# A change to a kernel

A Trainium2 kernel in Tile. Each change is traced through the code before it is run; then its result is given, and at the end why.

## The inputs

From the reference program:

~~~python
D_MODEL = 1024
BATCH = 1
SEQ = 2048
DEPTH = 1
CHUNK = 64
D_MIX = D_MODEL
M_WIDTH = D_MIX // 2
M_HEADS = 4
M_HEAD_DIM = M_WIDTH // M_HEADS
M_CONV = 4
F_WIDTH = D_MIX // 4
F_HEADS = 4
F_HEAD_DIM = F_WIDTH // F_HEADS
Q_BLOCK = 128
C_WIDTH = D_MIX - M_WIDTH - F_WIDTH
C_GROUPS = 4
C_KERNEL = 31
RMS_EPS = 1e-6
LN_EPS = 1e-5
IN_WIDTHS = (M_WIDTH, M_WIDTH, M_WIDTH, M_WIDTH, M_WIDTH, M_HEADS, M_HEADS,
             F_WIDTH, F_WIDTH, F_WIDTH, F_WIDTH, F_HEADS,
             C_WIDTH, C_WIDTH, C_WIDTH)
D_IN = 5 * M_WIDTH + 2 * M_HEADS + 4 * F_WIDTH + F_HEADS + 3 * C_WIDTH
kernel_name = "hybrid_mlstm_fox_conformer_adaln"
_first_inputs = setup_inputs
_narrow_inputs = setup_inputs
~~~

The reference program's inputs, by name, type and shape:

~~~text
x: float32 [1, 2048, 1024]
c: float32 [1, 1024]
norm_g: float32 [1, 1024]
w_ada: float32 [1, 1024, 3072]
b_ada: float32 [1, 3072]
w_in: float32 [1, 1024, 4364]
b_in: float32 [1, 4364]
m_conv_w: float32 [1, 4, 1024]
m_conv_b: float32 [1, 1024]
m_hn_g: float32 [1, 512]
c_dw_w: float32 [1, 31, 256]
c_dw_b: float32 [1, 256]
c_ln_g: float32 [1, 256]
c_ln_b: float32 [1, 256]
w_out: float32 [1, 1024, 1024]
final_g: float32 [1024]
~~~

## The kernel

This version passes the check below. Parts that the changes do not touch are left out, as marked.

~~~python
from contextlib import ExitStack
import concourse.bass as bass
import concourse.tile as tile
from concourse import mybir
from concourse.masks import make_identity
from concourse._compat import with_exitstack
F32 = mybir.dt.float32
F32R = mybir.dt.float32r
AF = mybir.ActivationFunctionType
ALU = mybir.AluOpType
AX = mybir.AxisListType
PSUM = bass.MemoryType.PSUM
DRAM = bass.MemoryType.DRAM
P = 128
S = 2048
D = 1024
KT = D // P
DIN = 4364
TB = 512
NB = S // TB
NTT = TB // P
H = 4
# ... lines 23 to 25 left out
MQ, MK, MV, MO, MZ, MI = 0, 512, 1024, 1536, 2048, 2560
FQ, FK, FV, FZ, FF = 2568, 2824, 3080, 3336, 3592
CA, CG, CZ = 3596, 3852, 4108
R_C, R_NG, R_BADA, R_BQK, R_BMZ, R_BFQ, R_BFZ, R_BCA = 0, 8, 16, 40, 48, 52, 56, 58
R_HN, R_MCB, R_MCW, R_DWB, R_LNG, R_LNB, R_END = 64, 68, 76, 108, 110, 112, 114
# ... lines 31 to 51 left out
):
    nc = tc.nc
    v, s, g, pe, dma = nc.vector, nc.scalar, nc.gpsimd, nc.tensor, nc.sync
    def dram(ap, offset, pattern):
        return bass.AP(tensor=ap.tensor, offset=offset, ap=pattern)
    def rows(ap, offset, n):
        return dram(ap, offset, [[P, n], [1, P]])
    def bcast(ap, offset, n):
        return dram(ap, offset, [[0, P], [1, n]])
    const = ctx.enter_context(tc.tile_pool(name="const", bufs=1))
# ... lines 62 to 68 left out
    nb_d = scratch.tile([H, S], F32, name="nb_d")
    rr_d = scratch.tile([NB, H, TB], F32, name="rr_d")
    ir_d = scratch.tile([NB, H, TB], F32, name="ir_d")
    ident = const.tile([P, P], F32, name="ident")
    make_identity(nc, ident)
    one = const.tile([P, 1], F32, name="one")
    g.memset(one, 1.0)
    nhalf = const.tile([P, 8], F32, name="nhalf")
    g.memset(nhalf, -0.5)
    cols = const.tile([P, R_END], F32, name="cols")
    colsh = const.tile([P, R_END], F32, name="colsh")
    colse = const.tile([P, 2], F32, name="colse")
    dww = const.tile([P, 62], F32, name="dww")
    gs = const.tile([P, KT], F32, name="gs")
    shift = const.tile([P, KT], F32, name="shift")
    csil = const.tile([P, KT], F32, name="csil")
    halo_m = const.tile([P, 8, 3], F32, name="halo_m")
    halo_c = const.tile([P, 2, 30], F32, name="halo_c")
    mcar = const.tile([H, 1], F32, name="mcar")
    ncar = const.tile([H, 1], F32, name="ncar")
# ... lines 89 to 95 stand in the diff
    hpool = left1.enter_context(tc.tile_pool(name="hpool", bufs=1))
    xpool = left1.enter_context(tc.tile_pool(name="xpool", bufs=2))
    ps1 = ExitStack()
    psp = ps1.enter_context(tc.tile_pool(name="psp", bufs=3, space=PSUM))
# ... lines 100 to 109 stand in the diff
            xt = xpool.tile([P, D], F32, name=f"x{b}_{tt}", tag="x", bufs=4)
            dma.dma_start(xt, x[0, b * TB + tt * P : b * TB + (tt + 1) * P, :])
            s2 = xpool.tile([P, 2], F32, name=f"s2{b}_{tt}", tag="s2", bufs=4)
            for n in range(2):
                sq = xpool.tile([P, TB], F32, name=f"sq{b}_{tt}{n}", tag="hf", bufs=2)
                s.activation(sq, xt[:, n * TB : (n + 1) * TB], AF.Square, accum_out=s2[:, n : n + 1])
            ss = xpool.tile([P, 1], F32, name=f"ss{b}_{tt}", tag="ss", bufs=4)
            v.tensor_tensor(ss, s2[:, 0:1], s2[:, 1:2], op=ALU.add)
            v.tensor_scalar(ss, ss, 1.0 / D, RMS_EPS, op0=ALU.mult, op1=ALU.add)
            g.tensor_tensor(ss, ss, nhalf[:, 0:1], op=ALU.pow)
            v.tensor_scalar(xt, xt, ss, None, op0=ALU.mult)
            xts.append(xt)
        hi, lo = [], []
        for k in range(KT):
            if pre is not None:
                pre(k)
            pt = psx.tile([P, 512], F32, name=f"xT{b}_{k}", tag="x")
            for tt in range(NTT):
# ... lines 128 to 135 stand in the diff
            lo.append(hl)
        return hi, lo
    def split_unit(name, pieces):
        width = sum(n for _, n in pieces)
        whs, wls = [], []
        for hf in range(2):
            wr = wraw.tile([P, 4, 268], F32, name=f"wr_{name}_{hf}", tag="wr")
            o = 0
            for col, n in pieces:
                dma.dma_start(
                    wr[:, :, o : o + n],
                    dram(w_in, hf * 4 * P * DIN + col, [[DIN, P], [P * DIN, 4], [1, n]]),
                )
                o += n
# ... lines 150 to 156 stand in the diff
            wls.append(wl)
        return whs, wls
# ... lines 159 to 173 stand in the diff
        useq.append((f"f1{b}", [(FK, 256)]))
    upos = [0]
    uready = []
    backlog = []
    stages = []
    def prefetch():
# ... lines 180 to 191 stand in the diff
    early = [1] * 3 + [0] * 3
    def proj_psum(name):
        if early:
            if early.pop():
                return psm.tile([P, 512], F32, name=name, tag="m")
        return psp.tile([P, 512], F32, name=name, tag="p")
    def mm_cm(name, w, h, m):
        ps = proj_psum(f"pc_{name}")
        cs = slice(m * P, (m + 1) * P)
        n = 0
        for k in range(KT):
            wh, wl = w[0][k // 4][:, k % 4, cs], w[1][k // 4][:, k % 4, cs]
            for a, r in ((wh, h[0][k]), (wh, h[1][k]), (wl, h[0][k])):
                pe.matmul(ps, a, r, start=(n == 0), stop=(n == 3 * KT - 1))
                n += 1
        return ps
    def mm_tm(name, w, h, tt, width):
        ps = proj_psum(f"pt_{name}")
        cs = slice(tt * P, (tt + 1) * P)
        n = 0
        for k in range(KT):
            wh, wl = w[0][k // 4][:, k % 4, 0:width], w[1][k // 4][:, k % 4, 0:width]
            for a, r in ((h[0][k], wh), (h[0][k], wl), (h[1][k], wh)):
                pe.matmul(ps[:, 0:width], a[:, cs], r, start=(n == 0), stop=(n == 3 * KT - 1))
                n += 1
        return ps
    def unit_v(b, h):
# ... lines 219 to 227 stand in the diff
                ps[:, 256:268].rearrange("p (a e) -> p a e", e=4),
                btok[:, 256:268].rearrange("p (a e) -> p a e", e=4),
                op=ALU.add,
            )
            vv = vf.rearrange("p (a b e) -> p a b e", b=2, e=64)
            vo = vs.rearrange("p (a b e) -> p a b e", b=2, e=128)
            hi = [vo[:, :, 0, 0:64], vo[:, :, 1, 64:128]]
            lo = [vo[:, :, 0, 64:128], vo[:, :, 1, 0:64]]
            for i in range(2):
                s.copy(hi[i], vv[:, :, i, :])
                v.tensor_tensor(lo[i], vv[:, :, i, :], hi[i].bitcast(F32), op=ALU.subtract)
            g.dma_start(v_d[b * NTT + tt], vs)
        return G
    def gates(b, G):
        xg = G.rearrange("p t (a e) -> p t a e", e=32)[:, :, 1:3, 0:4]
        ab = mpool.tile([P, NTT, 2, 4], F32, name=f"ab{b}", tag="ab", bufs=1)
        v.tensor_scalar(ab, xg, -1.0, None, op0=ALU.mult)
        v.tensor_tensor(ab, ab, xg, op=ALU.max)
        s.activation(ab, ab, AF.Exp, scale=-1.0)
        s.activation(ab, ab, AF.Ln, bias=one)
        v.tensor_scalar(xg, xg, 0.0, None, op0=ALU.min)
        v.tensor_tensor(xg, xg, ab, op=ALU.subtract)
        pg = psx.tile([P, 512], F32, name=f"pg{b}", tag="x")
        for tt in range(NTT):
            pe.transpose(pg[0:96, tt * P : (tt + 1) * P], G[:, tt, :], ident)
# ... lines 253 to 259 stand in the diff
        v.tensor_tensor_scan(nbr, o4.to_broadcast([H, TB]), pg[64:68, :], ncar, ALU.mult, ALU.subtract)
        v.tensor_copy(ncar, nbr[:, TB - 1 : TB])
        dma.dma_start(nb_d[:, b * TB : (b + 1) * TB], nbr)
        ones_c = o4.to_broadcast([H, P])
        for cc in range(NTT):
            sl = slice(cc * P, (cc + 1) * P)
            v.tensor_tensor_scan(br[:, sl], ones_c, pg[32:36, sl], 0.0, ALU.mult, ALU.add)
        ar = T2[0:4, :]
        v.tensor_tensor(ar, pg[0:4, :], br, op=ALU.subtract)
        v.tensor_copy(mp[:, 0:1], mcar)
        for cc in range(NTT):
            sl = slice(cc * P, (cc + 1) * P)
            last = cc * P + P - 1
            v.tensor_tensor_scan(rr[:, sl], ones_c, ar[:, sl], mp[:, cc : cc + 1], ALU.mult, ALU.max)
            v.tensor_tensor(mp[:, cc + 1 : cc + 2], br[:, last : last + 1], rr[:, last : last + 1], op=ALU.add)
        v.tensor_copy(mcar, mp[:, 4:5])
        v.tensor_scalar(nl, rr[:, P - 1 : TB : P], -1.0, None, op0=ALU.mult)
        v.tensor_tensor(br, br, rr, op=ALU.add)
        s.activation(T2[64:68, :], br, AF.Exp, scale=-1.0)
        for cc in range(NTT):
            sl = slice(cc * P, (cc + 1) * P)
            s.activation(ir[:, sl], rr[:, sl], AF.Exp, bias=mp[:, cc : cc + 1], scale=-1.0)
            s.activation(T2[32:36, sl], ar[:, sl], AF.Exp, bias=nl[:, cc : cc + 1], scale=1.0)
        dma.dma_start(rr_d[b], rr)
        dma.dma_start(ir_d[b], ir)
        pg2 = psx.tile([P, 512], F32, name=f"pg2{b}", tag="x")
        for tt in range(NTT):
            pe.transpose(pg2[:, tt * 96 : (tt + 1) * 96], T2[:, tt * P : (tt + 1) * P], ident[0:96, 0:96])
        gc = mpool.tile([P, NTT, 96], F32, name=f"gc{b}", tag="gc", bufs=2)
        v.tensor_copy(gc, pg2[:, 0 : NTT * 96].rearrange("p (t e) -> p t e", e=96))
        return gc
    def unit_fqk(b, h, which):
        w = load_unit(f"f{which}{b}")
        dst = (q_d, k_d)[which]
        for m in range(2):
            ps = mm_cm(f"f{which}{b}_{m}", w, h, m)
            qf = cpool.tile([P, 542], F32, name=f"qf{which}{b}{m}", tag="c")[:, 0:TB]
            if which == 0:
# ... lines 298 to 305 stand in the diff
            g.dma_start(dst[m, 1, :, b * TB : (b + 1) * TB], lo)
    def silu2(name, ps, bcol, pool, tag, bufs):
        f = cpool.tile([P, 542], F32, name=f"f_{name}", tag="c")[:, 0:TB]
        s.activation(f, ps, AF.Identity, bias=cols[:, bcol : bcol + 1])
        t = cpool.tile([P, 542], F32, name=f"t_{name}", tag="c")[:, 0:TB]
        s.activation(t, ps, AF.Tanh, bias=colsh[:, bcol : bcol + 1], scale=0.5)
        o = pool.tile([P, 542], F32, name=f"o_{name}", tag=tag, bufs=bufs)[:, 0:TB]
        v.scalar_tensor_tensor(o, t, 1.0, f, op0=ALU.add, op1=ALU.mult)
        return o
# ... lines 315 to 326 stand in the diff
        g.dma_start(yt_lo[row : row + P, b * TB : (b + 1) * TB], lo)
    def units_conv(b, h):
        wa = load_unit(f"ca{b}")
        av = []
        for m in range(2):
            ps = mm_cm(f"ca{b}_{m}", wa, h, m)
            f = cpool.tile([P, 542], F32, name=f"ca{b}_{m}", tag="c")
            s.activation(f[:, 0:TB], ps, AF.Identity, bias=cols[:, R_BCA + m : R_BCA + m + 1])
            av.append(f)
        wg = load_unit(f"cg{b}")
        accs = []
        for m in range(2):
            ps = mm_cm(f"cg{b}_{m}", wg, h, m)
            t = cpool.tile([P, 542], F32, name=f"tg{b}_{m}", tag="c")[:, 0:TB]
            s.activation(t, ps, AF.Tanh, bias=colsh[:, R_BCA + 2 + m : R_BCA + 3 + m], scale=0.5)
            u = cpool.tile([P, 542], F32, name=f"uc{b}_{m}", tag="c")
            g.tensor_copy(u[:, 0:30], halo_c[:, m, :])
            v.scalar_tensor_tensor(u[:, 30:542], t, 1.0, av[m][:, 0:TB], op0=ALU.add, op1=ALU.mult)
            g.tensor_copy(halo_c[:, m, :], u[:, TB : TB + 30])
            acc = cpool.tile([P, 542], F32, name=f"ac{b}_{m}", tag="c")[:, 0:TB]
            s.activation(acc, u[:, 0:TB], AF.Identity, bias=cols[:, R_DWB + m : R_DWB + m + 1],
                         scale=dww[:, m : m + 1])
            for j in range(1, 31):
                backlog.append(lambda acc=acc, u=u, i=2 * j + m, j=j: v.scalar_tensor_tensor(
                    acc, u[:, j : j + TB], dww[:, i : i + 1], acc, op0=ALU.mult, op1=ALU.add))
            accs.append(acc)
        return accs
    def conv_fin(b, h, accs):
        while backlog:
# ... lines 356 to 361 stand in the diff
            for tt in range(NTT):
                pe.transpose(pd[:, tt * P : (tt + 1) * P], accs[m][:, tt * P : (tt + 1) * P], ident)
            bs = cpool.tile([P, 8, 8], F32, name=f"bs{b}_{m}", tag="bs", bufs=2)
            for i in range(8):
                v.bn_stats(bs[:, i, 0:6], pd[:, i * 64 : (i + 1) * 64])
                v.bn_aggr(bs[:, i, 6:8], bs[:, i, 0:6])
            v.tensor_scalar(bs[:, :, 7], bs[:, :, 7], LN_EPS, None, op0=ALU.add)
            g.tensor_tensor(bs[:, :, 7], bs[:, :, 7], nhalf, op=ALU.pow)
            xt = cpool.tile([P, 542], F32, name=f"xtc{b}_{m}", tag="c")[:, 0:TB]
            xt3 = xt.rearrange("p (a e) -> p a e", e=64)
            v.tensor_tensor(xt3, pd.rearrange("p (a e) -> p a e", e=64),
                            bs[:, :, 6:7].to_broadcast([P, 8, 64]), op=ALU.subtract)
            v.tensor_tensor(xt3, xt3, bs[:, :, 7:8].to_broadcast([P, 8, 64]), op=ALU.mult)
            px = psx.tile([P, 512], F32, name=f"px{b}_{m}", tag="x")
            for tt in range(NTT):
                pe.transpose(px[:, tt * P : (tt + 1) * P], xt[:, tt * P : (tt + 1) * P], ident)
            xn = cpool.tile([P, 542], F32, name=f"xnc{b}_{m}", tag="c")[:, 0:TB]
            t = cpool.tile([P, 542], F32, name=f"tcv{b}_{m}", tag="c")[:, 0:TB]
            s.activation(t, px, AF.Tanh, bias=colsh[:, R_LNB + m : R_LNB + m + 1],
                         scale=colsh[:, R_LNG + m : R_LNG + m + 1])
# ... lines 382 to 390 left out
        for tt in range(NTT):
# ... lines 392 to 401 left out
        for tt in range(NTT):
# ... lines 403 to 408 left out
    def units_qk(b, h, hd):
        w = load_unit(f"qk{b}_{hd}")
        res = []
        for m in range(2):
# ... lines 413 to 418 left out
            acc = mpool.tile([P, TB], F32, name=f"am{b}_{hd}_{m}", tag="qk", bufs=4)
# ... lines 420 to 435 left out
    def mlstm(b, hd, q, k, v1, so, z, gc):
        nm = f"{b}_{hd}"
        j = hd % 2
        d = {}
        def big(tag, bufs):
            t = mpool.tile([P, TB], F32, name=f"{tag}{nm}", tag=tag, bufs=bufs)
            return t.rearrange("p (t e) -> p t e", e=P)
        def s0():
            E = big("E", 2)
            dma.dma_start(E, dram(rr_d, (b * H + hd) * TB, [[0, P], [P, NTT], [1, P]]))
            ib = big("ib", 2)
            dma.dma_start(ib, dram(ir_d, (b * H + hd) * TB, [[0, P], [P, NTT], [1, P]]))
            g.affine_select(out=E, in_=E, pattern=[[0, NTT], [1, P]], compare_op=ALU.is_ge,
                            fill=-NEG, base=0, channel_multiplier=-1)
            for cc in range(NTT):
                s.activation(E[:, cc, :], E[:, cc, :], AF.Exp, bias=gc[:, cc, hd : hd + 1], scale=-1.0)
            dec = mpool.tile([P, NTT], F32, name=f"dec{nm}", tag="dec", bufs=2)
            v.tensor_copy(dec, ib[:, :, P - 1])
            pk = psm.tile([P, 512], F32, name=f"pk{nm}", tag="m")
            for cc in range(NTT):
                pe.transpose(pk[:, cc * P : (cc + 1) * P], k[:, cc * P : (cc + 1) * P], ident)
            psT = psm.tile([P, 512], F32, name=f"psT{nm}", tag="m")
# ... lines 458 to 464 stand in the diff
            )
            v.scalar_tensor_tensor(E, psT.rearrange("p (t e) -> p t e", e=P), 0.25 * KS, E,
                                   op0=ALU.mult, op1=ALU.mult)
            v.scalar_tensor_tensor(ib, q.rearrange("p (t e) -> p t e", e=P), 0.5, ib,
                                   op0=ALU.mult, op1=ALU.mult)
            d.update(E=E, ib=ib, dec=dec, wk=wk)
        def s1():
            pu = [psm.tile([P, 512], F32, name=f"pu{nm}_{i}", tag="m") for i in range(2)]
            Cs = mpool.tile([P, 3, 129], F32, name=f"Cs{nm}", tag="Cs", bufs=2)
            for cc in range(NTT):
                pe.matmul(pu[cc // 3][:, (cc % 3) * 129 : (cc % 3 + 1) * 129], d["wk"][:, cc, :], v1[:, cc, j, :],
                          start=True, stop=True)
            cin = carry[hd]
            d["C"] = [cin] + [Cs[:, i, :] for i in range(3)]
            for cc in range(NTT - 1):
                v.scalar_tensor_tensor(Cs[:, cc, :], cin, d["dec"][:, cc : cc + 1],
                                       pu[0][:, cc * 129 : (cc + 1) * 129], op0=ALU.mult, op1=ALU.add)
                cin = Cs[:, cc, :]
            last = mpool.tile([P, 129], F32, name=f"car{nm}", tag=f"car{hd}", bufs=2)
            v.scalar_tensor_tensor(last, cin, d["dec"][:, 3:4], pu[1][:, 0:129], op0=ALU.mult, op1=ALU.add)
            carry[hd] = last
        def s2():
            hv = big("hv", 2)
# ... lines 488 to 506 left out
            for cc in range(NTT):
                v.tensor_scalar(hv[:, cc, :], hv[:, cc, :], st[:, cc, 6:7], st[:, cc, 0:1],
                                op0=ALU.subtract, op1=ALU.mult)
            d["hv"] = hv
        def s3():
            ph = psm.tile([P, 512], F32, name=f"ph{nm}", tag="m")
            for cc in range(NTT):
                pe.transpose(ph[:, cc * P : (cc + 1) * P], d["hv"][:, cc, :], ident)
            v.scalar_tensor_tensor(z, ph, colsh[:, R_HN + hd : R_HN + hd + 1], z, op0=ALU.mult, op1=ALU.mult)
            store_y(f"m{nm}", z, hd * P, b)
        return [s0, s1, s2, s3]
    def gate_row():
        gacc = xpool.tile([P, D], F32, name="gacc", tag="x", bufs=4)
        for k in range(KT):
            wt = xpool.tile([P, D], F32, name=f"wag{k}", tag="x", bufs=4)
            dma.dma_start(wt, dram(w_ada, k * P * 3 * D + 2 * D, [[3 * D, P], [1, D]]))
            if k == 0:
                v.tensor_scalar(gacc, wt, csil[:, 0:1], None, op0=ALU.mult)
            else:
# ... lines 526 to 540 stand in the diff
            (R_BFZ, b_in, FZ, 2), (R_BCA, b_in, CA, 6), (R_HN, m_hn_g, 0, 4),
            (R_MCB, m_conv_b, 0, 8), (R_MCW, m_conv_w, 0, 32), (R_DWB, c_dw_b, 0, 2),
# ... lines 543 to 558 stand in the diff
        v.tensor_tensor(csil, ct, cols[:, R_C : R_C + 8], op=ALU.mult)
        pta = psx.tile([P, 512], F32, name="pt_ada", tag="x")
        def ada_k(j):
            wt = apool.tile([P, KT, 2, P], F32, name=f"wa{j}", tag="wa", bufs=4)
            for i in range(2):
# ... lines 564 to 573 stand in the diff
                                   op0=ALU.add, op1=ALU.add)
            v.tensor_tensor(gs[:, j : j + 1], gs[:, j : j + 1], cols[:, R_NG + j : R_NG + j + 1], op=ALU.mult)
# ... lines 576 to 581 stand in the diff
    T2 = mpool.tile([96, TB], F32, name="T2", tag="T2", bufs=1)
    carry = [mpool.tile([P, 129], F32, name=f"car{i}", tag=f"car{i}", bufs=2) for i in range(H)]
    for t in G2 + [T2] + carry:
# ... lines 585 to 590 stand in the diff
            z = unit_z(b, h, pr)
# ... lines 592 to 599 stand in the diff
        conv_fin(b, h, accs)
        hn = hprep(b + 1) if b + 1 < NB else None
        unit_fqk(b, h, 0)
        unit_fqk(b, h, 1)
        h = hn
    while stages:
        stages.pop(0)()
    ps1.close()
    left1.close()
    right.close()
    fpool = ctx.enter_context(tc.tile_pool(name="fpool", bufs=2))
    opool = ctx.enter_context(tc.tile_pool(name="opool", bufs=2))
    wpool = ctx.enter_context(tc.tile_pool(name="wpool", bufs=1, side="right"))
    pss = ctx.enter_context(tc.tile_pool(name="pss", bufs=2, space=PSUM))
    pst = ctx.enter_context(tc.tile_pool(name="pst", bufs=2, space=PSUM))
# ... lines 615 to 644 stand in the diff
        nk = qd * TB + (pr + 1) * 256
        nch = qd + 1
        for qi in range(2):
            t0 = qd * TB + pr * 256 + qi * P
            nm = f"{qd}{hd}{pr}{qi}"
            qs = slice(pr * 256 + qi * P, pr * 256 + (qi + 1) * P)
            mx = fpool.tile([P, 16], F32, name=f"mx{nm}", tag="mx", bufs=6)
            Sc = []
            for ch in range(nch):
                W = min(TB, nk - ch * TB)
                Wq = W if ch < qd else W - P * (1 - qi)
                pq = pss.tile([P, 512], F32, name=f"pq{nm}{ch}", tag="s")
                pe.matmul(pq[:, 0:W], L["q", 0][:, qs], L["k", ch][:, 0:W], start=True, stop=False)
                pe.matmul(pq[:, 0:W], L["q", 1][:, qs], L["k", ch][:, 0:W], start=False, stop=True)
                nb = L["n", ch]
                if ch == qd:
                    nb = cpool.tile([P, 542], F32, name=f"nd{nm}", tag="c")[:, 0:TB]
                    g.affine_select(out=nb[:, 0:Wq], in_=L["n", ch][:, 0:Wq], pattern=[[-1, Wq]],
                                    compare_op=ALU.is_ge, fill=NEG, base=t0 - ch * TB, channel_multiplier=1)
                Sb = fpool.tile([P, TB], F32, name=f"S{nm}{ch}", tag="S", bufs=12)
                v.tensor_tensor_reduce(
                    Sb[:, 0:Wq], pq[:, 0:Wq], nb[:, 0:Wq], 1.0,
                    NEG if ch == 0 else mx[:, ch - 1 : ch], ALU.add, ALU.max, mx[:, ch : ch + 1])
                Sc.append((Sb, Wq))
                yield
            v.tensor_scalar(mx[:, 4:5], mx[:, qd : qd + 1], -1.0, None, op0=ALU.mult)
            for ch, (Sb, Wq) in enumerate(Sc):
                s.activation(Sb[:, 0:Wq], Sb[:, 0:Wq], AF.Exp, bias=mx[:, 4:5], accum_out=mx[:, 8 + ch : 9 + ch])
# ... lines 673 to 677 left out
            out_.append(([t for t, _ in Sc], mx))
    def fox_apply(qd, hp, hh, pr, L, Ps, sh):
        hd = hp * 2 + hh
        nk = qd * TB + (pr + 1) * 256
        n2 = nk // 256
        if hh == 0:
            sh["rt", pr] = fpool.tile([P, 2, P], F32, name=f"rt{qd}{hp}{pr}", tag="rt", bufs=4)
            sh["av", pr] = fpool.tile([P, 256], F32, name=f"av{qd}{hp}{pr}", tag="av", bufs=3)
        rt, yr = sh["rt", pr], sh["av", pr]
        for qi in range(2):
            v.tensor_copy(rt[:, qi, hh * 64 : (hh + 1) * 64], Ps[qi][1][:, 6:7].to_broadcast([P, 64]))
        pa = psa.tile([P, 512], F32, name=f"pa{qd}{hd}{pr}", tag="a")
        pend = []
        def av(k2, th, tl):
            for a in range(2):
                kk = k2 * 2 + a
                i = 1 - a if k2 == n2 - 1 else a
                w = L["v", kk // 4][:, kk % 4, :]
                pe.matmul(pa[:, 0:256], w, th[:, i, :], start=(kk == 0), stop=False)
                pe.matmul(pa[:, 0:256], w, tl[:, i, :], start=False, stop=(kk == nk // P - 1))
        for k2 in range(n2):
            diag = k2 == n2 - 1
            nm = f"{qd}{hd}{pr}{k2}"
            pt = pst.tile([P, 2, 256], F32, name=f"ptr{nm}", tag="t")
            for a in range(2):
                i = 1 - a if diag else a
                for qi in range(2):
                    if diag and a == 1 and qi == 0:
                        continue
                    kk = (k2 * 2 + a) * P
                    pe.transpose(pt[:, i, qi * P : (qi + 1) * P], Ps[qi][0][kk // TB][:, kk % TB : kk % TB + P], ident)
            th = fpool.tile([P, 2, 256], F32R, name=f"th{nm}", tag="th", bufs=4)
            tl = fpool.tile([P, 2, 256], F32R, name=f"tl{nm}", tag="tl", bufs=4)
            o = P if diag else 0
            f = lambda t: t.rearrange("p a e -> p (a e)")[:, o:512]
            if diag:
                g.memset(th.bitcast(F32)[:, 0, 0:P], 0.0)
                g.memset(tl.bitcast(F32)[:, 0, 0:P], 0.0)
            s.copy(f(th), f(pt))
            v.tensor_tensor(f(tl), f(pt), f(th.bitcast(F32)), op=ALU.subtract)
            pend.append((k2, th, tl))
            if len(pend) > 2:
                av(*pend.pop(0))
            yield
        while pend:
            av(*pend.pop(0))
            yield
        r0, r1 = (0, 64) if hh == 0 else (64, 0)
        lo = fpool.tile([P, 256], F32, name=f"lo{qd}{hd}{pr}", tag="lo", bufs=2)
        s.copy(lo[r0 : r0 + 64, :], pa[r1 : r1 + 64, 0:256])
        v.tensor_tensor(yr[r0 : r0 + 64, :], pa[r0 : r0 + 64, 0:256], lo[r0 : r0 + 64, :], op=ALU.add)
        if hh == 1:
            pb = psa.tile([P, 512], F32, name=f"pb{qd}{hp}{pr}", tag="a")
            for qi in range(2):
# ... lines 732 to 739 stand in the diff
    ybs = {}
    def outproj(qd):
        for tt in range(NTT):
            t0 = qd * TB + tt * P
            nm = f"{qd}{tt}"
            yts = []
            for e, src in ((0, yt_hi), (1, yt_lo)):
                ya = opool.tile([P, 6, P], F32R, name=f"ya{nm}{e}", tag=f"ya{e}", bufs=2)
                g.dma_start(ya, dram(src, t0, [[S, P], [P * S, 6], [1, P]]))
                yts.append(ya)
            xt = opool.tile([P, D], F32, name=f"xo{nm}", tag="x")
            dma.dma_start(xt, x[0, t0 : t0 + P, :])
            def lhs(k, e):
                if 4 <= k < 6:
                    return ybs[qd, tt // 2, k - 4][e][:, (tt % 2) * P : (tt % 2 + 1) * P]
                return yts[e][:, k if k < 4 else k - 2, :]
            s2 = opool.tile([P, 2], F32, name=f"s2o{nm}", tag="s2", bufs=3)
            for n in range(2):
                ns = slice(n * 512, (n + 1) * 512)
                po = pso.tile([P, 512], F32, name=f"po{nm}{n}", tag="o")
# ... lines 760 to 769 left out
            v.tensor_tensor(ss, s2[:, 0:1], s2[:, 1:2], op=ALU.add)
            v.tensor_scalar(ss, ss, 1.0 / D, RMS_EPS, op0=ALU.mult, op1=ALU.add)
            g.tensor_tensor(ss, ss, nhalf[:, 0:1], op=ALU.pow)
            v.scalar_tensor_tensor(xt, xt, ss, fg, op0=ALU.mult, op1=ALU.mult)
            dma.dma_start(out[0, t0 : t0 + P, :], xt)
    items = [(qd, hp, hh, pr) for qd in range(NB) for hp in range(2) for hh in range(2) for pr in range(2)]
    L, SH = {}, {}
    def loads(i):
        if i < len(items):
            qd, hp, hh, pr = items[i]
            if pr == 0:
                L[qd, hp, hh] = {}
                fox_loads(qd, hp, hh, L[qd, hp, hh])
                if hh == 0:
                    z = cpool.tile([P, 542], F32, name=f"sfz{qd}{hp}", tag="c")[:, 0:TB]
                    dma.dma_start(z, sfz_d[hp * P : (hp + 1) * P, qd * TB : (qd + 1) * TB])
                    SH[qd, hp] = {"z": z}
    def scores(i):
        res = []
        if i >= len(items):
# ... lines 790 to 832 stand in the diff
def kernel(**inputs):
    import numpy as _np
    import concourse.bacc as _bacc
    import concourse.tile as _tile
    from concourse import mybir as _mybir
    from concourse.bass_utils import run_bass_kernel_spmd as _run
    nc = _bacc.Bacc("TRN2", target_bir_lowering=False, num_devices=1)
    arrays, args = {}, []
    for name in _INS:
        a = _np.ascontiguousarray(inputs[name])
        arrays[f"in_{name}_dram"] = a
        args.append(nc.dram_tensor(f"in_{name}_dram", a.shape, _mybir.dt.from_np(a.dtype), kind="ExternalInput").ap())
    for i, (shape, dtype) in enumerate(_OUTS):
        dt = _mybir.dt.from_np(_np.dtype(dtype))
        args.append(nc.dram_tensor(f"out_{i}_dram", shape, dt, kind="ExternalOutput").ap())
# ... lines 848 to 852 left out
~~~

## The check

Each version is built for the chip and then run in the instruction-level simulator with its race detector on. The run must end, and the outputs must be finite and agree with the reference within bounds. A version can fail by a data race, a semaphore race, a deadlock, NaN or inf, wrong values, a read of memory that it has not written, or a refusal by the build. The simulator fills memory that was never written with NaN and refuses most reads of bytes that still belong to an earlier tile. Tile gives a tile its slot at its first write; tiles of one tag take their slots in the order in which the code first writes them, while other ready work may be reordered; a deadlock over slots is found when the kernel is built.

## Change 1, to the kernel above

~~~diff
--- before.py
+++ after.py
@@ -89,7 +89,8 @@
     for t in (halo_m, halo_c, mcar, ncar):
         g.memset(t, 0.0)
     cpool = ctx.enter_context(tc.tile_pool(name="cpool", bufs=10))
-    gpool = ctx.enter_context(tc.tile_pool(name="gpool", bufs=1))
+    hhpool = ctx.enter_context(tc.tile_pool(name="hhpool", bufs=HHB))
+    spool = ctx.enter_context(tc.tile_pool(name="spool", bufs=4))
     left1 = ExitStack()
     wraw = left1.enter_context(tc.tile_pool(name="wraw", bufs=2))
     wsp = left1.enter_context(tc.tile_pool(name="wsp", bufs=3))
@@ -100,10 +101,10 @@
     psx = ps1.enter_context(tc.tile_pool(name="psx", bufs=2, space=PSUM))
     psm = ps1.enter_context(tc.tile_pool(name="psm", bufs=3, space=PSUM))
     btok = xpool.tile([P, 268 + 1024], F32, name="btok", tag="btok", bufs=1)
-    s.dma_start(btok[:, 0:256], bcast(b_in, FV, 256))
-    s.dma_start(btok[:, 256:264], bcast(b_in, MI, 8))
-    s.dma_start(btok[:, 264:268], bcast(b_in, FF, 4))
-    s.dma_start(btok[:, 268:1292], bcast(b_in, MV, 1024))
+    g.dma_start(btok[:, 0:256], bcast(b_in, FV, 256))
+    g.dma_start(btok[:, 256:264], bcast(b_in, MI, 8))
+    g.dma_start(btok[:, 264:268], bcast(b_in, FF, 4))
+    g.dma_start(btok[:, 268:1292], bcast(b_in, MV, 1024))
     def hprep(b, pre=None):
         xts = []
         for tt in range(NTT):
@@ -128,8 +129,8 @@
                 pe.transpose(pt[:, tt * P : (tt + 1) * P], xts[tt][:, k * P : (k + 1) * P], ident)
             hf = xpool.tile([P, TB], F32, name=f"hf{b}_{k}", tag="hf", bufs=2)
             s.activation(hf, pt, AF.Identity, bias=shift[:, k : k + 1], scale=gs[:, k : k + 1])
-            hh = hpool.tile([P, TB], F32R, name=f"hh{b}_{k}", tag="hh", bufs=HBUFS)
-            hl = hpool.tile([P, TB], F32R, name=f"hl{b}_{k}", tag="hl", bufs=HBUFS)
+            hh = hhpool.tile([P, TB], F32R, name=f"hh{b}_{k}", tag="hh")
+            hl = hpool.tile([P, TB], F32R, name=f"hl{b}_{k}", tag="hl", bufs=HLB)
             s.copy(hh, hf)
             v.tensor_tensor(hl, hf, hh.bitcast(F32), op=ALU.subtract)
             hi.append(hh)
@@ -150,7 +151,7 @@
             wh = wsp.tile([P, 4, 268], F32R, name=f"wh_{name}_{hf}", tag="wh")
             wl = wsp.tile([P, 4, 268], F32R, name=f"wl_{name}_{hf}", tag="wl")
             s.copy(wh[:, :, 0:width], wr[:, :, 0:width])
-            (v, g)[hf].tensor_tensor(
+            g.tensor_tensor(
                 wl[:, :, 0:width], wr[:, :, 0:width], wh.bitcast(F32)[:, :, 0:width], op=ALU.subtract
             )
             whs.append(wh)
@@ -159,15 +160,14 @@
     useq = []
     for b in range(NB):
         useq.append((f"v{b}", [(FV, 256), (MI, 8), (FF, 4)]))
+        useq.append((f"ca{b}", [(CA, 256)]))
+        useq.append((f"cg{b}", [(CG, 256)]))
         for pr in range(2):
             useq.append((f"mv{b}_{pr}", [(MV + 256 * pr, 256)]))
             useq.append((f"mo{b}_{pr}", [(MO + 256 * pr, 256)]))
             for hd in (2 * pr, 2 * pr + 1):
                 useq.append((f"qk{b}_{hd}", [(MQ + P * hd, P), (MK + P * hd, P)]))
             useq.append((f"mz{b}_{pr}", [(MZ + 256 * pr, 256)]))
-            if pr == 0:
-                useq.append((f"ca{b}", [(CA, 256)]))
-                useq.append((f"cg{b}", [(CG, 256)]))
         useq.append((f"fz{b}", [(FZ, 256)]))
         useq.append((f"cz{b}", [(CZ, 256)]))
         useq.append((f"f0{b}", [(FQ, 256)]))
@@ -180,12 +180,14 @@
         if upos[0] < len(useq):
             uready.append((useq[upos[0]][0], split_unit(*useq[upos[0]])))
             upos[0] += 1
+    def run_stage():
+        if stages:
+            stages.pop(0)()
     def load_unit(name):
         prefetch()
-        for _ in range(min(8, len(backlog))):
+        for _ in range(min(6, len(backlog))):
             backlog.pop(0)()
-        if stages:
-            stages.pop(0)()
+        run_stage()
         nm, w = uready.pop(0)
         assert nm == name
         return w
@@ -219,9 +221,9 @@
         w = load_unit(f"v{b}")
         G = G2[b % 2]
         for tt in range(NTT):
-            vs = mpool.tile([P, H * P], F32R, name=f"vs{b}{tt}", tag="sph", bufs=3)
+            vs = spool.tile([P, H * P], F32R, name=f"vs{b}{tt}", tag="sph")
             ps = mm_tm(f"v{b}_{tt}", w, h, tt, 268)
-            vf = mpool.tile([P, 256], F32, name=f"vf{b}_{tt}", tag="vf", bufs=2)
+            vf = cpool.tile([P, 542], F32, name=f"vf{b}_{tt}", tag="c")[:, 0:256]
             v.tensor_tensor(vf, ps[:, 0:256], btok[:, 0:256], op=ALU.add)
             v.tensor_tensor(
                 G[:, tt, :].rearrange("p (a e) -> p a e", e=32)[:, :, 0:4],
@@ -253,7 +255,7 @@
         o4 = one[0:H, 0:1]
         nbr, br, rr, ir = [
             mpool.tile([P, TB], F32, name=f"gr{tg}{b}", tag=tg, bufs=n)[0:H, :]
-            for tg, n in (("wk", 1), ("E", 2), ("hv", 2), ("ib", 2))
+            for tg, n in (("wk", 2), ("E", 2), ("hv", 2), ("ib", 2))
         ]
         mp = mpool.tile([H, 8], F32, name=f"mp{b}", tag="mp", bufs=2)
         nl = mpool.tile([H, 4], F32, name=f"nl{b}", tag="nl", bufs=2)
@@ -298,8 +300,8 @@
                 s.activation(qf, ps, AF.Identity, bias=colse[:, m : m + 1], scale=0.125)
             else:
                 s.activation(qf, ps, AF.Identity, bias=cols[:, R_BFQ + 2 + m : R_BFQ + 3 + m])
-            hi = mpool.tile([P, TB], F32R, name=f"qh{which}{b}{m}", tag="sph", bufs=3)
-            lo = mpool.tile([P, TB], F32R, name=f"ql{which}{b}{m}", tag="spl", bufs=2)
+            hi = spool.tile([P, TB], F32R, name=f"qh{which}{b}{m}", tag="sph")
+            lo = spool.tile([P, TB], F32R, name=f"ql{which}{b}{m}", tag="spl")
             s.copy(hi, qf)
             v.tensor_tensor(lo, qf, hi.bitcast(F32), op=ALU.subtract)
             g.dma_start(dst[m, 0, :, b * TB : (b + 1) * TB], hi)
@@ -315,12 +317,14 @@
     def unit_fz(b, h):
         w = load_unit(f"fz{b}")
         for m in range(2):
+            if m == 1:
+                run_stage()
             ps = mm_cm(f"fz{b}_{m}", w, h, m)
             o = silu2(f"fz{b}_{m}", ps, R_BFZ + m, cpool, "c", 10)
             dma.dma_start(sfz_d[m * P : (m + 1) * P, b * TB : (b + 1) * TB], o)
     def store_y(name, yv, row, b):
-        hi = mpool.tile([P, TB], F32R, name=f"yh_{name}", tag="sph", bufs=3)
-        lo = mpool.tile([P, TB], F32R, name=f"yl_{name}", tag="spl", bufs=2)
+        hi = spool.tile([P, TB], F32R, name=f"yh_{name}", tag="sph")
+        lo = spool.tile([P, TB], F32R, name=f"yl_{name}", tag="spl")
         s.copy(hi, yv)
         v.tensor_tensor(lo, yv, hi.bitcast(F32), op=ALU.subtract)
         g.dma_start(yt_hi[row : row + P, b * TB : (b + 1) * TB], hi)
@@ -356,6 +360,8 @@
             backlog.pop(0)()
         wz = load_unit(f"cz{b}")
         for m in range(2):
+            if m == 1:
+                run_stage()
             ps = mm_cm(f"cz{b}_{m}", wz, h, m)
             cz = silu2(f"cz{b}_{m}", ps, R_BCA + 4 + m, cpool, "c", 10)
             pd = psx.tile([P, 512], F32, name=f"pd{b}_{m}", tag="x")
@@ -458,7 +464,7 @@
             for cc in range(NTT):
                 sl = slice(cc * P, (cc + 1) * P)
                 pe.matmul(psT[:, sl], k[:, sl], q[:, sl], start=True, stop=True)
-            wk = big("wk", 1)
+            wk = big("wk", 2)
             v.scalar_tensor_tensor(
                 wk, pk.rearrange("p (t e) -> p t e", e=P), 0.5 * KS,
                 gc[:, :, 32 + hd : 33 + hd].to_broadcast([P, NTT, P]), op0=ALU.mult, op1=ALU.mult,
@@ -526,15 +532,18 @@
                 v.scalar_tensor_tensor(gacc, wt, csil[:, k : k + 1], gacc, op0=ALU.mult, op1=ALU.add)
         ones = xpool.tile([P, P], F32, name="ones", tag="hf", bufs=2)
         g.memset(ones, 1.0)
-        gate_b = gpool.tile([P, D], F32, name="gate_b")
-        dma.dma_start(gate_b, bcast(b_ada, 2 * D, D))
+        gts = []
         for n in range(2):
+            gt = hhpool.tile([P, 512], F32, name=f"gate{n}", tag="hh")
+            dma.dma_start(gt, bcast(b_ada, 2 * D + n * 512, 512))
             pg = psx.tile([P, 512], F32, name=f"pt_gate{n}", tag="x")
             pe.matmul(pg, ones, gacc[:, n * 512 : (n + 1) * 512], start=True, stop=True)
-            v.tensor_tensor(gate_b[:, n * 512 : (n + 1) * 512], pg, gate_b[:, n * 512 : (n + 1) * 512], op=ALU.add)
-        return gate_b
+            v.tensor_tensor(gt, pg, gt, op=ALU.add)
+            gts.append(gt)
+        return gts
     with tc.tile_pool(name="ada", bufs=4, side="right") as apool:
-        r1 = apool.tile([P, P], F32, name="r1", tag="r1", bufs=1)
+        r1 = apool.tile([R_BQK, P], F32, name="r1", tag="r1", bufs=1)
+        r3 = apool.tile([R_END - R_BQK, P], F32, name="r3", tag="r3", bufs=1)
         pieces = [
             (R_C, c, 0, 8), (R_NG, norm_g, 0, 8), (R_BADA, b_ada, 0, 24),
             (R_BQK, b_in, MQ, 8), (R_BMZ, b_in, MZ, 4), (R_BFQ, b_in, FQ, 4),
@@ -543,16 +552,15 @@
             (R_LNG, c_ln_g, 0, 2), (R_LNB, c_ln_b, 0, 2),
         ]
         for r, ap, off, n in pieces:
-            s.dma_start(r1[r : r + n, :], rows(ap, off, n))
+            if r < R_BQK:
+                dma.dma_start(r1[r : r + n, :], rows(ap, off, n))
+            else:
+                g.dma_start(r3[r - R_BQK : r - R_BQK + n, :], rows(ap, off, n))
         r2 = apool.tile([62, P], F32, name="r2", tag="r2", bufs=1)
-        s.dma_start(r2, rows(c_dw_w, 0, 62))
+        g.dma_start(r2, rows(c_dw_w, 0, 62))
         pt = psx.tile([P, 512], F32, name="pt_cols", tag="x")
-        pe.transpose(pt[:, 0:R_END], r1[0:R_END, :], ident[0:R_END, 0:R_END])
-        pe.transpose(pt[:, 256:318], r2, ident[0:62, 0:62])
-        v.tensor_copy(cols, pt[:, 0:R_END])
-        v.tensor_scalar(colsh, pt[:, 0:R_END], 0.5, None, op0=ALU.mult)
-        v.tensor_scalar(dww, pt[:, 256:318], 0.5, None, op0=ALU.mult)
-        v.tensor_scalar(colse, cols[:, R_BFQ : R_BFQ + 2], 0.125, None, op0=ALU.mult)
+        pe.transpose(pt[:, 0:R_BQK], r1, ident[0:R_BQK, 0:R_BQK])
+        v.tensor_copy(cols[:, 0:R_BQK], pt[:, 0:R_BQK])
         ct = apool.tile([P, KT], F32, name="ct", tag="ct", bufs=1)
         s.activation(ct, cols[:, R_C : R_C + 8], AF.Tanh, scale=0.5)
         v.tensor_scalar(ct, ct, 0.5, 0.5, op0=ALU.mult, op1=ALU.add)
@@ -564,10 +572,13 @@
                 dma.dma_start(wt[:, :, i, :], dram(w_ada, i * D + j * P, [[3 * D, P], [P * 3 * D, KT], [1, P]]))
             acc = apool.tile([P, 2, P], F32, name=f"wacc{j}", tag="wacc", bufs=2)
             v.tensor_scalar(acc, wt[:, 0], csil[:, 0:1], None, op0=ALU.mult)
-            for k in range(1, KT):
+            for k in range(1, KD):
                 v.scalar_tensor_tensor(acc, wt[:, k], csil[:, k : k + 1], acc, op0=ALU.mult, op1=ALU.add)
             for i in range(2):
-                pe.matmul(pta[:, 2 * j + i : 2 * j + i + 1], acc[:, i, :], one, start=True, stop=True)
+                pc = pta[:, 2 * j + i : 2 * j + i + 1]
+                for k in range(KD, KT):
+                    pe.matmul(pc, wt[:, k, i, :], csil[:, k : k + 1], start=(k == KD), stop=False)
+                pe.matmul(pc, acc[:, i, :], one, start=False, stop=True)
             r = R_BADA + j
             v.tensor_tensor(shift[:, j : j + 1], pta[:, 2 * j : 2 * j + 1], cols[:, r : r + 1], op=ALU.add)
             v.scalar_tensor_tensor(gs[:, j : j + 1], pta[:, 2 * j + 1 : 2 * j + 2], cols[:, r + 8 : r + 9], one,
@@ -576,6 +587,13 @@
             if j == 0:
                 prefetch()
         h = hprep(0, ada_k)
+        pt = psx.tile([P, 512], F32, name="pt_cols2", tag="x")
+        pe.transpose(pt[:, R_BQK:R_END], r3, ident[0 : R_END - R_BQK, 0 : R_END - R_BQK])
+        pe.transpose(pt[:, 256:318], r2, ident[0:62, 0:62])
+        v.tensor_copy(cols[:, R_BQK:R_END], pt[:, R_BQK:R_END])
+        v.tensor_scalar(colsh, cols, 0.5, None, op0=ALU.mult)
+        v.tensor_scalar(dww, pt[:, 256:318], 0.5, None, op0=ALU.mult)
+        v.tensor_scalar(colse, cols[:, R_BFQ : R_BFQ + 2], 0.125, None, op0=ALU.mult)
     right = ExitStack()
     mpool = right.enter_context(tc.tile_pool(name="mpool", bufs=2, side="right"))
     G2 = [mpool.tile([P, NTT, 96], F32, name=f"G{i}", tag=f"G{i}", bufs=1) for i in range(2)]
@@ -585,6 +603,7 @@
         g.memset(t, 0.0)
     for b in range(NB):
         gc = gates(b, unit_v(b, h))
+        accs = units_conv(b, h)
         for pr in range(2):
             v1, so = units_vo(b, h, pr)
             qks = [units_qk(b, h, 2 * pr + j) for j in range(2)]
@@ -592,8 +611,6 @@
             ml = [mlstm(b, 2 * pr + j, *qks[j], v1, so, z[j], gc) for j in range(2)]
             for st2 in zip(*ml):
                 stages.append(lambda st2=st2: [f() for f in st2])
-            if pr == 0:
-                accs = units_conv(b, h)
         unit_fz(b, h)
         if b == NB - 1:
             gate_b = gate_row()
@@ -615,30 +632,33 @@
     psa = ctx.enter_context(tc.tile_pool(name="psa", bufs=2, space=PSUM))
     pso = ctx.enter_context(tc.tile_pool(name="pso", bufs=2, space=PSUM))
     fg = wpool.tile([P, D], F32, name="fg")
-    dma.dma_start(fg, bcast(final_g, 0, D))
     wo_hi, wo_lo = [], []
-    for k in range(KT):
+    def prep_out(k):
+        if k == 0:
+            dma.dma_start(fg, bcast(final_g, 0, D))
         wr = opool.tile([P, D], F32, name=f"wor{k}", tag="x")
         dma.dma_start(wr, w_out[0, k * P : (k + 1) * P, :])
-        v.tensor_tensor(wr, wr, gate_b, op=ALU.mult)
+        for n in range(2):
+            ns = slice(n * 512, (n + 1) * 512)
+            v.tensor_tensor(wr[:, ns], wr[:, ns], gate_b[n], op=ALU.mult)
         wh = wpool.tile([P, D], F32R, name=f"woh{k}")
         wl = wpool.tile([P, D], F32R, name=f"wol{k}")
         s.copy(wh, wr)
-        g.tensor_tensor(wl, wr, wh.bitcast(F32), op=ALU.subtract)
+        v.tensor_tensor(wl, wr, wh.bitcast(F32), op=ALU.subtract)
         wo_hi.append(wh)
         wo_lo.append(wl)
     def fox_loads(qd, hp, hh, dst):
         hd = hp * 2 + hh
         for e in range(2):
-            t = fpool.tile([P, TB], F32R, name=f"q{qd}{hd}{e}", tag=f"q{e}", bufs=2)
+            t = hhpool.tile([P, TB], F32R, name=f"q{qd}{hd}{e}", tag="hh")
             g.dma_start(t, dram(q_d, ((hp * 2 + e) * P + hh * 64) * S + qd * TB, [[0, 2], [S, 64], [1, TB]]))
             dst["q", e] = t
         for ch in range(qd + 1):
             nt = cpool.tile([P, 542], F32, name=f"n{qd}{hd}{ch}", tag="c")[:, 0:TB]
             dma.dma_start(nt, dram(nb_d, hd * S + ch * TB, [[0, P], [1, TB]]))
-            kt = fpool.tile([P, TB], F32R, name=f"k{qd}{hd}{ch}", tag="K", bufs=5)
+            kt = hhpool.tile([P, TB], F32R, name=f"k{qd}{hd}{ch}", tag="hh")
             g.dma_start(kt, dram(k_d, (hp * 2 * P + hh * 64) * S + ch * TB, [[P * S, 2], [S, 64], [1, TB]]))
-            vt = fpool.tile([P, NTT, P], F32R, name=f"v{qd}{hd}{ch}", tag="V", bufs=5)
+            vt = hhpool.tile([P, TB], F32R, name=f"v{qd}{hd}{ch}", tag="hh").rearrange("p (t e) -> p t e", e=P)
             g.dma_start(vt, v_d[ch * NTT : (ch + 1) * NTT, :, hd * P : (hd + 1) * P].rearrange("t p e -> p t e"))
             dst["n", ch], dst["k", ch], dst["v", ch] = nt, kt, vt
     def fox_scores(qd, hd, pr, L, out_):
@@ -732,8 +752,11 @@
                 pe.matmul(pb[:, qi * P : (qi + 1) * P], rt[:, qi, :], ident, start=True, stop=True)
             v.scalar_tensor_tensor(yr, pb[:, 0:256], 0.5, yr, op0=ALU.mult, op1=ALU.mult)
             v.tensor_tensor(yr, yr, sh["z"][:, pr * 256 : (pr + 1) * 256], op=ALU.mult)
-            yh = fpool.tile([P, 256], F32R, name=f"ybh{qd}{hp}{pr}", tag="ybh", bufs=6)
-            yl = fpool.tile([P, 256], F32R, name=f"ybl{qd}{hp}{pr}", tag="ybl", bufs=6)
+            if pr == 0:
+                sh["y"] = (spool.tile([P, TB], F32R, name=f"ybh{qd}{hp}", tag="sph"),
+                           spool.tile([P, TB], F32R, name=f"ybl{qd}{hp}", tag="spl"))
+            ps_ = slice(pr * 256, (pr + 1) * 256)
+            yh, yl = sh["y"][0][:, ps_], sh["y"][1][:, ps_]
             s.copy(yh, yr)
             v.tensor_tensor(yl, yr, yh.bitcast(F32), op=ALU.subtract)
             ybs[qd, pr, hp] = (yh, yl)
@@ -790,43 +813,64 @@
             return iter(()), res
         qd, hp, hh, pr = items[i]
         return fox_scores(qd, hp * 2 + hh, pr, L[qd, hp, hh], res), res
+    DEPTH = (4, 2, 1, 1)
+    nst = [2 * (it[0] + 1) for it in items]
+    gens, ress = {}, {}
+    nload = [0]
+    def advance(i):
+        while nload[0] < len(items) and nload[0] <= i + 2:
+            loads(nload[0])
+            nload[0] += 1
+        if i < len(items) and i not in gens:
+            gens[i], ress[i] = scores(i)
+    advance(0)
+    for _ in gens[0]:
+        pass
+    cur = [1]
     fill = []
-    loads(0)
-    gen, res = scores(0)
-    for _ in gen:
-        pass
+    fill_left = [0]
+    credit = 0.0
     for i, (qd, hp, hh, pr) in enumerate(items):
-        loads(i + (2 if pr == 0 else 1))
-        gen, nres = scores(i + 1)
-        nA = 0 if i + 1 >= len(items) else 2 * (items[i + 1][0] + 1)
-        nB = (qd * TB + (pr + 1) * 256) // 256 + 2
+        nB = qd * 2 + pr + 3
+        if i < KT:
+            prep_out(i)
+        todo = 0
+        last = min(i + DEPTH[qd], len(items) - 1)
+        advance(last)
+        for n in range(cur[0], last + 1):
+            advance(n)
+            todo += nst[n]
         nF = 0
         if fill:
-            left = sum(2 * ((items[n][0] * 2 + items[n][3] + 1) + 2) for n in range(i, (qd + 1) * 8)) / 2
+            left = sum(items[n][0] * 2 + items[n][3] + 3 for n in range(i, (qd + 1) * 8))
             nF = fill_left[0] * nB / left
         a = f = 0.0
-        for step, _ in enumerate(fox_apply(qd, hp, hh, pr, L[qd, hp, hh], res, SH[qd, hp])):
-            a += nA / nB
+        for _ in fox_apply(qd, hp, hh, pr, L[qd, hp, hh], ress[i], SH[qd, hp]):
+            a += todo / nB
             f += nF / nB
             while a >= 1.0 - 1e-9:
-                next(gen, None)
                 a -= 1.0
+                while cur[0] <= last and next(gens[cur[0]], 1) == 1:
+                    cur[0] += 1
             while f >= 1.0 - 1e-9:
                 if next(fill[0], 1) is None:
                     fill_left[0] -= 1
                 f -= 1.0
-        for _ in gen:
-            pass
-        res = nres
+        while cur[0] <= last:
+            for _ in gens[cur[0]]:
+                pass
+            cur[0] += 1
         if i % 8 == 7:
             if fill:
                 for _ in fill.pop(0):
                     pass
             fill.append(outproj(qd))
-            fill_left = [NTT * 16]
+            fill_left[0] = NTT * 16
     for _ in fill.pop(0):
         pass
-HBUFS = 12
+KD = 6
+HHB = 14
+HLB = 9
 _INS = ['x', 'c', 'norm_g', 'w_ada', 'b_ada', 'w_in', 'b_in', 'm_conv_w', 'm_conv_b', 'm_hn_g',
         'c_dw_w', 'c_dw_b', 'c_ln_g', 'c_ln_b', 'w_out', 'final_g']
 _OUTS = [((1, 2048, 1024), 'float32')]
~~~

### Trace

1. The diff, hunk by hunk.
- `gpool` goes. `hhpool` (bufs 14) and `spool` (bufs 4) come, both on `ctx`, so they live through both phases.
- The `btok` loads move to the GpSimd queue.
- `hh` moves to `hhpool`; `hl` gets 9 slots.
- The `wl` subtraction of `split_unit` is always on `g`.
- `ca` and `cg` move ahead of the `pr` loop, in `useq` and in the main loop.
- `run_stage` is new; the backlog drains 6 per load; `fz` and `cz` each run one more stage.
- `vs`, `hi`, `lo` move to "sph"/"spl" in `spool`; `vf` moves to "c".
- "wk" gets 2 slots.
- The gate becomes two "hh" tiles.
- `r1` splits into `r1` and `r3`; the second transpose moves behind `hprep(0)`.
- `ada_k` does k = 6, 7 on PE.
- `prep_out(k)` is deferred; q, k, v loads move to "hh"; `yh`, `yl` move to `spool`.
- A new driver runs scores ahead by `DEPTH`.

2. Constants. Is anything read from `cols` early? `r1` holds rows 0 to 39 (8+8+24), `r3` rows 40 to 113. `ada_k` reads `cols` columns 16+j, 24+j and 8+j, all below 40, written by `v.tensor_copy(cols[:, 0:R_BQK], ...)`. `colsh` is computed from `cols` after the second copy, so all 114 columns exist by then. Its first readers come in the main loop.

3. PSUM in `ada_k`. Can a start clear an open group in the `pta` bank? Per column: k=6 with `start=True`, k=7, then `acc` with `stop=True`. The group for i=0 ends before i=1 starts. The Trainium skill, "PSUM — Partial Sum Buffer", states that a first matmul clears the bits and leaves the data, so column 2j survives until `shift` reads it. The sum covers k 0 to 5 through `acc` and 6, 7 on PE. Tag "x" (2 slots): `pta` holds one, the `xT` tiles rotate in the other, `pt_cols2` follows both.

4. Unit order. `useq` gives v, ca, cg, mv, mo, qk, qk, mz; the loop calls `unit_v`, `units_conv`, `units_vo`, `units_qk`, `unit_z`, which matches the assert. Stages: four are pushed per pair. Pair 0 drains at mv, mo, qk, qk of pair 1; pair 1 drains at fz, fz m=1, cz, cz m=1. Each block ends with `stages` empty. The 60 backlog items drain 6 at a time over ten loads, reaching zero before fz. Meanwhile `u` and `acc` hold 4 of the 10 "c" slots; the "c" use of `units_qk` is in lines left out.

5. "hh" in phase one. Blocks 0 to 2: 8 live plus `hprep(b+1)`, which takes 6 free slots; k=6 waits for the old tiles, read by `unit_fqk` on PE. `hl` has one spare: `hl` k=1 waits for the matmuls of `unit_fqk(b, h, 1)`. Do those depend on a blocked "hf" or "x" tile? They need "wh", "wl", "p", "c" and "sph" slots only, and ready work may be reordered, so they finish and free the slots. In block 3, 8 + 2 gate tiles = 10 ≤ 14.

6. "hh" in phase two. The gates stay until `prep_out(7)`, leaving 12 for i ≤ 7. `fox_loads` takes 2 + 2(qd+1) tiles per head: 4, 6, 8, 10. `advance(i)` loads up to item i+2.
- `advance(0)`: heads at items 0 and 2.
- i=0: `last` = 4, loads to item 6. All four heads of qd 0 are written in code, 16 tiles against 12.
- Order in the tag: q,q,k,v of heads 0, 1, 2 fill the 12 slots. Head 3's q and k wait for head 0's q and k, whose last reader is scores(1). That needs only "s", "S", "mx" and "c", so it closes if those do.

7. "S" (12) and "mx" (6) at qd 0. Each item takes 2 `mx` and 2 `Sb`. At i=0 items 0 to 4 are scored: 10 `mx` tiles against 6 slots. `mx` of item 0 is last read by `v.tensor_copy(rt[...], Ps[qi][1][:, 6:7]...)` at the head of `fox_apply(0)`; item 1's by `fox_apply(1)`, later in code than scores(4). So item 3 waits on apply(0), and item 4 waits on apply(1). Does apply(1) need anything behind item 4's `mx`? Item 4's `pq` tiles take both "s" slots and wait at `tensor_tensor_reduce`. Apply(1) uses "rt", "av", "a", "t", "th", "tl", "lo". None of these is written by the scores, so it runs and frees two `mx`. The effective depth shrinks to three items without a cycle.

8. "c" at qd 0. Code order before apply(0): n(h0), z(hp0), n(h1), `nd` ×2 of item 0, then n(h2), z(hp1), n(h3): 8 tiles, then `nd` of items 1 to 4. The `nd` of item 0 free quickly. Long-lived: 4 n + 2 z = 6, leaving 4 for `nd`. At i=2, `last` = 6 loads item 8: 2 n + z. At i=4, item 10: 2 n. Then live are z(0,1), n(h3), 3 and 2 more, about 7, ahead of `nd` of items 7 and 8. The count stays under 10.

9. "hh" across qd, the middle trips. At i=4 item 10 loads before scores(7), but scores allocate no "hh". Holders: 2 gates, v(h2), head 3, item 8's 6 tiles: 13; item 10 waits on releases such as those of scores(7), apply(5) and apply(7), which need no new "hh". `prep_out` uses opool "x" only.

10. qd 3, depth 1. At i=23 `last` = 24, loads run to item 26. "hh": heads of 10 tiles, strictly in head order; the head under apply always has its tiles first, and the next waits on it. "c" is the tighter tag. Code order: loads(24) at i=21: 4 n + z; loads(26) at i=23: 4 n; then `nd` of item 24. Live at that point: z(2,1), until apply(23); n of head (2,1,1), free after scores(23), whose `nd` precede loads(26) in code; z(3,0), 4 n, 4 n. That is 1 + 1 + 4 + 4 = 10. `nd` of item 24 must wait for a slot. z(2,1) is released by apply(23), which writes no "c" tile, so one slot opens, and the `nd` tiles of items 24, 25 pass through it one by one.

11. i=25: `last` = 26, loads(28): 4 n + z(3,1), before `nd` of item 26. Scores(25) were finished in code at i=24, so n of head 24 are free. Live: z(3,0), 4 n of head 26, 4 n of head 28, z(3,1) = 10. `nd` of item 26 is the eleventh. Who can release? n(26) need scores(26) and (27), which need that `nd` (`ch == qd`, and `mx[:, ch]` chains into the softmax). n(28) need scores(28), whose `nd` come later still. z(3,0) is read by `sh["z"][:, pr*256:...]` under `hh == 1`, in apply(26) and apply(27), which need scores(26). z(3,1) needs apply(31). Do n for ch 0 to 2 of head 26 free early? Scores(27) also reads them: its `Sb` and `mx` tiles come in tag order after those of item 26's diagonal chunk, whose first write reads `nd`. They stay. All ten holders wait on the eleventh tile.

12. Did the old driver avoid this? `loads(i + (2 if pr == 0 else 1))` issued loads(28) at i=26, after the `nd` of item 26, and before those of 27. That count also looks like 10 at `nd` of item 27; there, in scores(27), qi=1's chunks follow qi=0's diagonal, so step 11's counting would block the passing code as well. The loads(28) call also repeats at i=27. The disagreement lies in `SH`/`L`: the old code reloaded and replaced them, so the first copies had no reader and freed at once. The old order is thus consistent with passing, and step 11 stands.

13. Remaining. `ybs` holds 2 "sph" per qd, 4 across overlapping qd, within bufs 4. SBUF grows by `hhpool` and `spool` in phase two while q, K, V, ybh, ybl and the gate leave; the total cannot be formed.

14. Weighing. The slot cycle on "c" in step 11 holds on every schedule, given first writes in code order, and the build finds such a cycle. An SBUF refusal is possible but unshown. The forecast is a deadlock.

Verdict before the run: it deadlocks (chance of passing: 14 in 100).

### Result

The version deadlocked.

~~~text
DeadlockException: Deadlock detected!
Tile nd3100_13177 (needed by I-13178, InstTensorScalarAffineSelect from kernel.py::682) is waiting for a slot of tag 'c' of pool 'cpool' (bufs=10); all of that tag's slots are held by n310_12637, n311_12643, n312_12649, n313_12655, n320_13057, n321_13063, n322_13069, n323_13075, sfz30_12287, sfz31_13081.
Tile pq31011_13242 (needed by I-13243, InstMatmult from kernel.py::677) is waiting for a slot of tag 's' of pool 'pss' (bufs=2); all of that tag's slots are held by pq31003_13174, pq31010_13223.
Tile k321_13065 (needed by I-13066, InstDMACopy from kernel.py::660) is waiting for a slot of tag 'hh' of pool 'hhpool' (bufs=14); all of that tag's slots are held by k310_12639, k311_12645, k312_12651, k313_12657, k320_13059, q310_12633, q311_12635, q320_13053, q321_13055, v310_12641, v311_12647, v312_12653, v313_12659, v320_13061.
Tile po310_14594 (needed by I-14595, InstMatmult from kernel.py::786) is waiting for a slot of tag 'o' of pool 'pso' (bufs=2); all of that tag's slots are held by po300_14525, po301_14553.
Tile xo32_14660 (needed by I-14661, InstDMACopy from kernel.py::774) is waiting for a slot of tag 'x' of pool 'opool' (bufs=2); all of that tag's slots are held by xo30_14522, xo31_14591.
Tile ya330_14725 (needed by I-14726, InstDMACopy from kernel.py::771) is waiting for a slot of tag 'ya0' of pool 'opool' (bufs=2); all of that tag's slots are held by ya310_14587, ya320_14656.
Tile ya331_14727 (needed by I-14728, InstDMACopy from kernel.py::771) is waiting for a slot of tag 'ya1' of pool 'opool' (bufs=2); all of that tag's slots are held by ya311_14589, ya321_14658.
If the tiles on a line above must be live at the same time, raise bufs= for their tag or give some of them another tag.
  line 892, in kernel: with _tile.TileContext(nc, schedule_with_timeline_sim=True) as tc:
~~~

## Trying a fix

Step 11 found it: nd3100 is item 26's `nd`; the ten holders are n310 to n313, n320 to n323, sfz30 and sfz31. Loads(28) comes too early through `i + 2`. One item ahead would still precede item 27's `nd`, so qd 3 loads need no lookahead.

~~~diff
--- before.py
+++ after.py
@@ -819,5 +819,5 @@
     nload = [0]
     def advance(i):
-        while nload[0] < len(items) and nload[0] <= i + 2:
+        while nload[0] < len(items) and nload[0] <= i + 2 * (items[nload[0]][0] < 3):
             loads(nload[0])
             nload[0] += 1
~~~

Loads(28) now follows scores(27) in code, so head 26's n tiles can free; six long-lived "c" tiles remain, sfz30, sfz31 and four n, leaving room for `nd`. In "hh", the four v under apply plus ten new tiles make exactly 14. "sph" and "spl" reach 4 of 4. Loads below qd 3 keep their order, which the build got past. No space is added; a hidden SBUF refusal or race remains possible. Chance of passing: 85 in 100.

The patched version passed the check.

The run confirms that the slot cycle is gone and that no build refusal or race hid behind it; the patched version was not run on a chip. The patch cures the fault for the check. It gives up the early loading of every qd 3 head, where the failing build got past loads(24) and loads(26): "qd 3 loads need no lookahead" is wider than loads(28), the call at fault.

## Why change 1 failed

Two rules decide: the check states that tiles of one tag are first written in code order, and a slot frees only after its tile's last use. In the earlier kernel, `loads(28)` ran at i=26, after the `nd` of item 26, and again at i=27. The repeat replaced the entries in `L` and `SH`, so the first copies had no reader and could free (read from the code).

On a chip. The build stops while the instructions are being ordered, so no program exists and nothing reaches a chip.

On a chip. The build stops while the instructions are being ordered, so no program exists and nothing reaches a chip.

The trace in hindsight. Step 11 decided it. Two middle steps misplace item 7. Step 9, "item 10 loads before scores(7)", is false: at i=3 `last` = 7, so scores(7) is drained one trip before `loads(10)` at i=4. Step 8, "ahead of `nd` of items 7 and 8", is false of item 10's loads for the same reason: `loads(10)` precedes the `nd` of item 8, not those of item 7; `loads(8)` precedes both. Neither changes a finding. Two steps also say "only" too widely. Step 5 leaves out "spl", which `lo` takes, and "wr", which `split_unit` takes; step 9 leaves out `wh`, `wl` and `fg`, which `prep_out` writes in `wpool`. None of these touches the slot cycle on "c".

Step 11 is loose on `mx`: only the diagonal chunk's `Sb` is first written by the instruction that reads `nd`, while `mx` is first written at ch 0, so the order of "S" carries that argument. Step 4 left the "c" use of `units_qk` to left-out lines, and step 13 left SBUF space open. The patched version changes no pool, tag or buffer count and passes, so both doubts close for the check.

To carry over. When a change moves loads further ahead of their readers, count the long-lived tiles of each shared tag at every trip, those with the most chunks first. Check that a short-lived tile which those readers need first still finds a free slot.
